# A change to a kernel

A Trainium2 kernel in raw Bass. Each change is traced through the code before it is run; then its result is given, and at the end why.

## The inputs

From the reference program:

~~~python
D_MODEL = 1024
BATCH = 1
SEQ = 512
DEPTH = 1
CHUNK = 64
Q_BLOCK = 128
SB_HEADS = 8
SB_HD = 64
SB_DIM = SB_HEADS * SB_HD
ML_HEADS = 4
ML_HD = 128
ML_DIM = ML_HEADS * ML_HD
CONV_W = 4
MEM_LEN = 256
MEM_HEADS = 4
MEM_HD = 128
MEM_DIM = MEM_HEADS * MEM_HD
N_BRANCH = 3
N_KEYS = 128
N_EXPERTS = N_KEYS * N_KEYS
PEER_HEADS = 8
PEER_QDIM = 256
PEER_HALF = PEER_QDIM // 2
PEER_TOPK = 16
PEER_BLOCK = 128
EPS = 1e-6
IN_COLS = 3 * SB_DIM + 3 * ML_DIM + 2 * ML_HEADS + ML_DIM + MEM_DIM + N_BRANCH * D_MODEL
kernel_name = "hybrid_stickbreak_mlstm_memxattn_peer"
_drawn_inputs = setup_inputs
def setup_inputs(seed: int = 0) -> dict:
    key = jax.random.key(seed)
    ks = jax.random.split(key, 26)
    def nrm(k, shape, scale):
        return jax.random.normal(k, shape, jnp.float32) * scale
    L = DEPTH
    return {
        "x": nrm(ks[0], (BATCH, SEQ, D_MODEL), 1.0),
        "mem": nrm(ks[1], (BATCH, MEM_LEN, D_MODEL), 1.0),
        "g_mix": 1.0 + nrm(ks[2], (L, D_MODEL), 0.1),
        "w_in": nrm(ks[3], (L, D_MODEL, IN_COLS), D_MODEL ** -0.5),
        "b_igate": nrm(ks[4], (L, ML_HEADS), 0.1),
        "b_fgate": 3.0 + nrm(ks[5], (L, ML_HEADS), 0.5),
        "conv_w": nrm(ks[6], (L, CONV_W, 2 * ML_DIM), 0.5),
        "conv_b": nrm(ks[7], (L, 2 * ML_DIM), 0.02),
        "ml_norm_g": 1.0 + nrm(ks[8], (L, ML_HD), 0.1),
        "mem_norm_g": 1.0 + nrm(ks[9], (L, D_MODEL), 0.1),
        "w_mem_kv": nrm(ks[10], (L, D_MODEL, 2 * MEM_DIM), D_MODEL ** -0.5),
        "q_norm_g": 1.0 + nrm(ks[11], (L, MEM_HD), 0.1),
        "k_norm_g": 1.0 + nrm(ks[12], (L, MEM_HD), 0.1),
        "w_sb_o": nrm(ks[13], (L, SB_DIM, D_MODEL), SB_DIM ** -0.5),
        "w_ml_o": nrm(ks[14], (L, ML_DIM, D_MODEL), ML_DIM ** -0.5),
        "w_mem_o": nrm(ks[15], (L, MEM_DIM, D_MODEL), MEM_DIM ** -0.5),
        "b_gate": nrm(ks[16], (L, N_BRANCH * D_MODEL), 0.1),
        "w_out": nrm(ks[17], (L, D_MODEL, D_MODEL), D_MODEL ** -0.5),
        "g_ffn": 1.0 + nrm(ks[18], (L, D_MODEL), 0.1),
        "w_peer_q": nrm(ks[19], (L, D_MODEL, PEER_HEADS * PEER_QDIM), D_MODEL ** -0.5),
        "peer_k1": nrm(ks[20], (L, PEER_HEADS, N_KEYS, PEER_HALF), PEER_HALF ** -0.5),
        "peer_k2": nrm(ks[21], (L, PEER_HEADS, N_KEYS, PEER_HALF), PEER_HALF ** -0.5),
        "peer_u": nrm(ks[22], (L, N_EXPERTS, D_MODEL), D_MODEL ** -0.5),
        "peer_v": nrm(ks[23], (L, N_EXPERTS, D_MODEL), 0.5),
    }
def setup_inputs(seed=0):
    import zlib
    import numpy as np
    out = dict(_drawn_inputs(seed))
    spreads = {}
    factors = {'b_igate': 64.0, 'conv_b': 3.348, 'q_norm_g': 3.16, 'k_norm_g': 3.259}
    for name, (base, spread) in spreads.items():
        noise = np.random.default_rng([zlib.crc32(name.encode()), seed]).standard_normal(out[name].shape)
        drawn = base * np.exp(spread * noise) if base else spread * noise
        out[name] = __import__('jax').numpy.asarray(drawn.astype(out[name].dtype))
    for name, factor in factors.items():
        out[name] = (out[name] * factor).astype(out[name].dtype)
    return out
~~~

## The kernel

This version passes the check below. Parts that the changes do not touch are left out, as marked.

~~~python
from contextlib import ExitStack
import concourse.bass as bass
import numpy as np
from concourse import mybir
F32 = mybir.dt.float32
F32R = mybir.dt.float32r
BF16 = mybir.dt.bfloat16
U32 = mybir.dt.uint32
ALU = mybir.AluOpType
ACT = mybir.ActivationFunctionType
AX = mybir.AxisListType
P = 128
T = 512
TT = T // P
D = 1024
KD = D // P
# ... lines 17 to 21 left out
HD = 128
BANK = 512
CAUSAL_AT = [0, 512, 1024, 896]
CAUSAL = 1280
EPS = 1e-6
HD_SCALE = HD ** -0.5
# ... lines 28 to 38 left out
RING, N_PRE = 0, NKEYS
# ... lines 40 to 44 left out
SPREAD = 128.0
KEEP = 1.0 - 1.0 / SPREAD
I_T, I_IF, I_N, I_KV, I_G, I_BR, I_OUT, I_PQ = 0, 16, 17, 33, 41, 65, 77, 85
ITEMS = 101
# ... lines 49 to 54 left out
DVE_LOW = (0, I_IF + 1) + tuple(I_KV + d for d in (1, 2, 4, 5, 7, 8, 10, 11)) + (I_PQ - 1,)
# ... lines 56 to 66 left out
C_MIX, C_MEM, C_FFN, C_BGATE, C_CONVW, C_CONVB, C_MLG, C_QG, C_KG, NCOLS = 0, 8, 16, 24, 48, 80, 88, 89, 90, 91
def at_least(eng, sem, value):
    if isinstance(value, int) and value <= 0:
        return
    eng.wait_ge(sem, value)
def build(nc, A, out, gates_dram, pre_dram, acts_dram):
    ctx = ExitStack()
    with ctx:
        def sb(name, cols, dt=F32, rows=P):
            return ctx.enter_context(nc.sbuf_tensor(name, [rows, cols], dt))
        def sem(name):
            return ctx.enter_context(nc.semaphore(name))
# ... lines 79 to 82 left out
        eps_col = sb("eps_col", 1)
        cols = sb("cols", NCOLS)
        qg_scaled = sb("qg_scaled", 1)
        bif = sb("bif", 2, rows=4)
        sums = sb("sums", 64)
        roots = sb("roots", 64)
        rstd = sb("rstd", 64)
# ... lines 90 to 93 left out
        def carve(name, at, size, dt=F32):
            assert at + size <= STORE, (name, at + size)
            with ExitStack() as held:
                if at:
                    held.enter_context(nc.sbuf_tensor("before_" + name, [P, at], F32))
                place[name] = held.enter_context(nc.sbuf_tensor(name, [P, size], dt))
            return place[name][:, :]
        def carve_r(name, at, size):
            return carve(name, at, size, F32R)
# ... lines 103 to 137 left out
        x_again = carve("x_again", 26624, 4096)
        y_r = carve_r("y_r", 30720, 12288)
# ... lines 140 to 149 stand in the diff
        qryT = carve("qryT", 26624, 2048)
        keysT = carve("keysT", 28672, 2048)
# ... lines 152 to 169 left out
        mems3 = mems.rearrange("p (t d) -> p t d", d=D)
        def parts(x, k, t):
            return x.rearrange("p (w k t) -> p w k t", w=2, k=k, t=t)
        xr4 = parts(xT_r, KD, T)
        mr4 = parts(memT_r, KD, MEM)
# ... lines 175 to 181 stand in the diff
        projT3 = projT.rearrange("p (g t) -> p g t", t=T)
        mergedT3 = mergedT.rearrange("p (g t) -> p g t", t=T)
# ... lines 184 to 206 left out
        r_abs, r_f, r_lf, r_b, r_a, r_max, r_m, r_zero = (row(n) for n in range(8))
        r_all3 = r_all.rearrange("p (h t) -> p h t", t=T)
        S_X, S_Q, S_K, S_ML, S_H = 0, 6, 22, 30, 46
# ... lines 210 to 226 left out
        lists = [Lists(0), Lists(1)]
        x2 = x_two.rearrange("p (k t) -> p k t", t=T)
        vr = vraw.rearrange("p (s c) -> p s c", c=D)
        u2 = [u.rearrange("p (w c) -> p w c", w=2) for u in u_pairs]
# ... lines 231 to 242 left out
        ps = ctx.enter_context(nc.psum_tensor("ps", [P, 8 * BANK], F32))
        def bank(b, n=1):
            return ps[:, b * BANK:(b + n) * BANK]
# ... lines 246 to 252 stand in the diff
        mem_in = sem("mem_in")
# ... lines 254 to 264 stand in the diff
        pre_back = [sem(f"pre_back{s}") for s in range(4)]
# ... lines 266 to 272 stand in the diff
        rest_made, keep_summed = sem("rest_made"), sem("keep_summed")
        suffix_done, a_ready, y_done, y_out = sem("suffix_done"), sem("a_ready"), sem("y_done"), sem("y_out")
# ... lines 275 to 278 left out
            sem("ml_squared"), sem("ml_rooted"), sem("ml_normed"), sem("mlT_done"), sem("mlT_out"))
        qkT_done, qkT_out = sem("qkT_done"), sem("qkT_out")
# ... lines 281 to 288 stand in the diff
        oh_ready, e2_ready, gate_done, gate_out = sem("oh_ready"), sem("e2_ready"), sem("gate_done"), sem("gate_out")
# ... lines 290 to 295 left out
        x2_made = sem("x2_made")
# ... lines 297 to 315 left out
        def _(pool):
# ... lines 317 to 337 left out
            def low_ws(base, count):
                def four(o, m):
                    for q in range(m):
                        n = base + q
                        pool.wait_ge(w_hi_ready, o * 4 + n)
                        pool.tensor_tensor(wr4[:, n % 2, 1, :], raw3[:, n % 4, :], wr4[:, n % 2, 0, :].bitcast(F32),
                                           ALU.subtract).then_inc(w_lo_ready, 1)
                if count >= 4:
                    with pool.Fori(0, count // 4) as o:
                        four(o, 4)
                if count % 4:
                    four(count // 4, count % 4)
            pool.wait_ge(w_in[1], 16)
            pool.wait_ge(w_lo_dve, 1)
            pool.tensor_copy(wr4[:, 1, 0, :], raw3[:, 1, :]).then_inc(w_one_hi, 1)
            pool.wait_ge(w_one_hi, 1)
            pool.tensor_tensor(wr4[:, 1, 1, :], raw3[:, 1, :], wr4[:, 1, 0, :].bitcast(F32),
                               ALU.subtract).then_inc(w_lo_ready, 1)
            low_ws(2, I_IF - 2)
            pool.wait_ge(w_hi_ready, I_IF)
            raw_k = raw3[:, I_IF % 4, :].rearrange("p (k c) -> p k c", c=P)
            hi_k = wr4[:, I_IF % 2, 0, :].rearrange("p (k c) -> p k c", c=P)
            for i, done in ((0, if_low), (32, w_lo_ready)):
                pool.tensor_tensor(hi_k[:, :, 64 + i:64 + i + MLH], raw_k[:, :, i:i + MLH],
                                   hi_k[:, :, i:i + MLH].bitcast(F32), ALU.subtract).then_inc(done, 1)
            low_ws(I_IF + 2, I_KV - 1 - I_IF)
            for n in (I_KV + 3, I_KV + 6, I_KV + 9):
                low_ws(n, 1)
            low_ws(I_KV + 12, I_G + 6 - I_KV)
            for h in range(MLH):
# ... lines 368 to 376 stand in the diff
            for n in range(N_TOP):
                pool.wait_ge(u_hi, n + 1)
                pool.tensor_tensor(u2[n % 4][:, 1, :], u_raw[n % 4], u2[n % 4][:, 0, :].bitcast(F32),
                                   ALU.subtract).then_inc(u_lo, 1)
        @block.sync
        def _(sp):
            for i in range(TT):
                sp.dma_start(xs3[:, i, :], A["x"][i * P:(i + 1) * P, :]).then_inc(x_in[i], 16)
            def load_item(n, s, skip=0, made_by_dve=1):
                wait_low_w(sp, n - 4, made_by_dve)
                w = weights_of(n) if isinstance(n, int) else n + skip
                sp.dma_start(raw3[:, s, :], A["w"][w]).then_inc(w_in[s], 16)
            load_item(0, 0)
            sp.dma_start(cols[:, :], A["cols"]).then_inc(params_in, 16)
# ... lines 391 to 394 left out
            sp.dma_start(wf_raw.rearrange("p (k c) -> p k c", c=MLH),
                         A["w"][I_IF + 1].rearrange("p (k c) -> p k c", c=P)[:, :, 0:MLH]).then_inc(if_in, 16)
            for n in range(4, 8):
                load_item(n, n % 4)
            with sp.Fori(2, I_IF // 4) as i:
                for s in range(4):
                    load_item(i * 4 + s, s)
            for n in range(I_IF, I_IF + 8):
                load_item(n, n % 4)
            with sp.Fori((I_IF + 8) // 4, (I_KV - 1) // 4) as i:
# ... lines 405 to 420 stand in the diff
            sp.wait_ge(my_done, NH)
# ... lines 422 to 432 left out
            def load_items(first, last, made_by_dve):
                with sp.Fori((first - I_OUT) // 4, (last - I_OUT) // 4) as i:
                    for s in range(4):
                        load_item(i * 4 + (I_OUT + s), (I_OUT + s) % 4, 1, made_by_dve)
            load_items(I_OUT, I_PQ, MIX_LOW)
            for n in range(I_PQ, I_PQ + 4):
# ... lines 439 to 445 stand in the diff
                sp.dma_start(u_raw[s], A["u"][n]).then_inc(u_in[s], 16)
            def load_v(n, s):
                at_least(sp, v_lo, n - 3)
# ... lines 449 to 457 left out
            def load_act(n, s):
                at_least(sp, w_full, n - 3)
                sp.dma_start(ai3[:, s, :], acts_dram[n]).then_inc(act_back[s], 16)
            sp.wait_ge(item_done, I_OUT)
            for n in range(2):
                load_u(n, n)
            sp.wait_ge(hT_done, KD)
            for n in range(2, 4):
                load_u(n, n)
            def spill(n, s):
                sp.wait_ge(gelu_done, n + 1)
                sp.dma_start(acts_dram[n], as3[:, s, :]).then_inc(act_stored[s], 16)
# ... lines 470 to 523 left out
            for h in range(2):
                c_ = slice(h * BANK, (h + 1) * BANK)
# ... lines 526 to 529 left out
        def _(pe):
            def turn(dst, src, rows_=P):
                return pe.transpose(dst, src, ident[0:rows_, 0:rows_])
            def take_item(n, made_by_dve=1):
                wait_low_w(pe, n, made_by_dve)
            def first_item(n, act, high, low, turn_last):
                pe.wait_ge(w_hi_ready, max(n, 1))
                for k in range(KD + 1):
                    if k == 2:
                        pe.wait_ge(low, 1)
                        turn_last()
                    if k < KD:
                        pe.wait_ge(high, k + 1)
                        pe.matmul(bank(0), wr4[:, n % 2, 0, k * P:(k + 1) * P], act[:, 0, k, :],
                                  start=k == 0, stop=False)
                        if k == 0:
                            take_item(n)
                        pe.matmul(bank(0), wr4[:, n % 2, 1, k * P:(k + 1) * P], act[:, 0, k, :],
                                  start=False, stop=False)
                    if k:
                        pe.wait_ge(low, k)
                        ins = pe.matmul(bank(0), wr4[:, n % 2, 0, (k - 1) * P:k * P], act[:, 1, k - 1, :],
                                        start=False, stop=k == KD)
                ins.then_inc(item_done, 1)
# ... lines 554 to 650 left out
            def half(h):
# ... lines 652 to 769 left out
            def branch(b):
                pe.wait_ge(y_lo, b + 1)
                for i in range(4):
# ... lines 773 to 778 left out
                    for e in range(2):
                        for k in range(4):
                            for ww, wa in PARTS:
                                at = (wa * 4 + k) * T
                                act = y_r[:, at:at + T] if isinstance(b, int) else y_r[:, bass.ds(b * 8 * T + at, T)]
                                ins = pe.matmul(bank(b0 + e), wr4[:, n % 2, ww, (e * 4 + k) * P:(e * 4 + k + 1) * P],
                                                act, start=k == 0 and ww + wa == 0, stop=k == 3 and ww == 1)
                    ins.then_inc(item_done, 1)
# ... lines 787 to 798 stand in the diff
                    for ww, wa in PARTS:
                        ins = pe.matmul(bank(4 + t), gr4[:, wa, 2 * j + k, t * P:(t + 1) * P],
                                        wr4[:, n % 2, ww, k * BANK:(k + 1) * BANK],
                                        start=False, stop=j == 3 and k == 1 and ww == 1, skip_group_check=True)
# ... lines 803 to 806 left out
            take_item(I_PQ - 1)
            out_part(3, 0).then_inc(out_tile, 1)
# ... lines 809 to 836 stand in the diff
                for t in range(TT):
# ... lines 838 to 840 left out
                ins.then_inc(score_done, 1)
# ... lines 842 to 849 stand in the diff
                    key_scores(g, g)
            for n in range(4, 16):
                pe.wait_ge(pq_out, n - 3)
                t_item(I_PQ + n, (I_PQ + n) % 2, n % 4, hr4)
# ... lines 854 to 862 left out
            def up(n, s, first=0, last=16):
                for i in range(first, last):
                    k, w = i // 2, i % 2
# ... lines 866 to 872 stand in the diff
            def down(s, q, start=False, stop=False):
# ... lines 874 to 887 left out
            pe.wait_ge(x2_made, KD)
# ... lines 889 to 940 left out
        def _(act):
            steps = [0]
            def link(ins):
                steps[0] += 1
                ins.then_inc(act_step, 1)
                act.wait_ge(act_step, steps[0])
# ... lines 947 to 954 left out
            def root_x(i):
                act.activation(roots[:, i:i + 1], sums[:, i:i + 1], ACT.Sqrt, bias=eps_col[:, :],
                               scale=1.0 / D).then_inc(rooted, 1)
# ... lines 958 to 967 left out
            def mem_norm():
# ... lines 969 to 971 left out
                act.activation(roots[:, TT:S_Q], sums[:, TT:S_Q], ACT.Sqrt, bias=eps_col[:, :],
                               scale=1.0 / D).then_inc(rooted, 1)
            def high_w(n, q):
                act.wait_ge(w_in[q], (n // 4 + 1) * 16 if isinstance(n, int) else n * 4 + (16 - 4 * q))
                at_least(act, item_done, n - 1)
                act.activation(wr4[:, q % 2, 0, :], raw3[:, q, :], ACT.Copy).then_inc(w_hi_ready, 1)
            high_w(0, 0)
            act.wait_ge(params_in, 32)
            for k in range(KD):
                act.wait_ge(turned, k + 1)
                act.activation(xr4[:, 0, k, :], block_bank(k), ACT.Copy,
                               scale=cols[:, C_MIX + k:C_MIX + k + 1]).then_inc(xT_hi, 1)
# ... lines 984 to 1023 left out
            act.activation(roots[:, S_Q:S_ML], sums[:, S_Q:S_ML], ACT.Sqrt, bias=eps_col[:, :],
                           scale=1.0 / HD).then_inc(qk_rooted, 1)
# ... lines 1026 to 1069 left out
            act.activation(roots[:, S_ML:S_H], sums[:, S_ML:S_H], ACT.Sqrt, bias=eps_col[:, :],
                           scale=1.0 / HD).then_inc(ml_rooted, 1)
# ... lines 1072 to 1081 left out
            def mem_exp(h):
                act.wait_ge(mmax_ready, h + 1)
                at_least(act, mpT_done, h - 1)
                for t in range(TT):
                    at = (h % 2) * 2 * BANK + t * MEM
                    d = 8 + (h % 2) * 4 + t
                    ins = act.activation(probs[h % 2][:, t * MEM:(t + 1) * MEM], ps[:, at:at + MEM], ACT.Exp,
                                         bias=den[:, (h % 2) * 4 + t:(h % 2) * 4 + t + 1], accum_out=den[:, d:d + 1])
# ... lines 1090 to 1102 left out
            for h in range(MLH):
                act.wait_ge(mlT_done, h + 1)
                act.activation(yT[1][:, h, :], bank(h), ACT.Copy, scale=cols[:, C_MLG:C_MLG + 1]).then_inc(mlT_out, 1)
            act.wait_ge(mlT_out, MLH)
            act.activation(y_r[:, 4096:6144], y_mlT, ACT.Copy).then_inc(y_hi, 1)
            act.wait_ge(my_out, NH)
            act.wait_ge(y_lo, 2)
            act.activation(y_r[:, 8192:10240], y_memT, ACT.Copy).then_inc(y_hi, 1)
# ... lines 1111 to 1113 left out
            def merged_hi(q):
                act.wait_ge(gated, 10 + 2 * q)
                act.activation(merged_r[:, q * D:(q + 1) * D], mergedT[:, q * D:(q + 1) * D], ACT.Copy).then_inc(m_hi, 1)
# ... lines 1117 to 1125 left out
            def square_h(b, t):
                c_ = S_H + 4 * (1 - b) + t
# ... lines 1128 to 1153 stand in the diff
                act.activation(sc3[:, s % 2, :], bank(4 + s % 2), ACT.Copy).then_inc(score_out, 1)
            def high_u(n, s):
                act.wait_ge(u_in[s], (n - s) * 4 + 16 if isinstance(n, int) else n * 4 + (16 - 4 * s))
                at_least(act, u_done, n - 3)
                act.activation(u2[s][:, 0, :], u_raw[s], ACT.Copy, scale=KEEP).then_inc(u_hi, 1)
            def query(n):
                act.wait_ge(item_done, I_PQ + n + 1)
                at_least(act, score_done, n - 3)
                act.activation(qryT3[:, n % 4, :], bank(n % 4), ACT.Copy).then_inc(pq_out, 1)
                if n < 14:
                    high_w(I_PQ + n + 2, (I_PQ + n + 2) % 4)
                if n == 14:
# ... lines 1166 to 1171 stand in the diff
                    act.wait_ge(act_stored[s], (n - s) * 4 if isinstance(n, int) else n * 4 - 4 * s)
                act.activation(as3[:, s, :], bank(s % 2), ACT.Gelu).then_inc(gelu_done, 1)
            for n in range(16):
                query(n)
            act.wait_ge(item_done, ITEMS)
            high_u(1, 1)
# ... lines 1178 to 1184 stand in the diff
                if n < N_TOP - 1:
                    high_u(n + 3, (n + 3) % 4)
                if n in EXP_AFTER:
                    gate_exp(EXP_AFTER.index(n))
            def gate_copy(g, i):
                act.wait_ge(gate_done, g + 1)
                act.activation(stage4[:, i // 4 % 2, :, (i % 4) * GT:(i % 4 + 1) * GT],
                               bank(2 + 2 * (i % 4 % 3), 2).rearrange("p (q k) -> p k q", k=NKEYS),
                               ACT.Copy).then_inc(gate_out, 1)
# ... lines 1194 to 1231 left out
        def _(dve):
            steps = [0]
            def link(ins):
                steps[0] += 1
                ins.then_inc(dve_step, 1)
                dve.wait_ge(dve_step, steps[0])
            dve.wait_ge(const_made, 4)
            dve.tensor_tensor(rest_r, neg_ones[:, :], neg_tri[:, :], ALU.subtract).then_inc(rest_made, 1)
            dve.wait_ge(x_in[1], 16)
            dve.scalar_tensor_tensor(out=work[:, D:2 * D], in0=xs3[:, 1, :], scalar=1.0, in1=xs3[:, 1, :], op0=ALU.mult,
                                     op1=ALU.mult, accum_out=sums[:, 1:2]).then_inc(squared, 1)
            def low_w(n):
                dve.wait_ge(w_hi_ready, max(n, 1))
                dve.tensor_tensor(wr4[:, n % 2, 1, :], raw3[:, n % 4, :], wr4[:, n % 2, 0, :].bitcast(F32),
                                  ALU.subtract).then_inc(w_lo_dve, 1)
            for i in range(TT):
                dve.wait_ge(rooted, i + 1)
                link(dve.reciprocal(rstd[:, i:i + 1], roots[:, i:i + 1]))
# ... lines 1250 to 1256 stand in the diff
                                         in1=xr4[:, 0, k, :].bitcast(F32), op0=ALU.mult,
                                         op1=ALU.subtract).then_inc(xT_out, 1)
            dve.wait_ge(rooted, TT + 1)
            link(dve.reciprocal(rstd[:, TT:S_Q], roots[:, TT:S_Q]))
            for i in range(MT):
                dve.tensor_scalar(mems3[:, i, :], mems3[:, i, :], rstd[:, TT + i:TT + i + 1], None,
                                  ALU.mult).then_inc(scaled, 1)
            for k in range(KD):
                g_ = cols[:, C_MEM + k:C_MEM + k + 1]
                dve.wait_ge(turned, KD + k // 2 * 2 + 2)
                src = bank(4 + k // 2)[:, k % 2 * MEM:(k % 2 + 1) * MEM]
                dve.tensor_scalar(mr4[:, 0, k, :], src, g_, None, ALU.mult).then_inc(memT_hi, 1)
                dve.wait_ge(memT_hi, k + 1)
                dve.scalar_tensor_tensor(out=mr4[:, 1, k, :], in0=src, scalar=g_,
                                         in1=mr4[:, 0, k, :].bitcast(F32), op0=ALU.mult,
                                         op1=ALU.subtract).then_inc(memT_out, 1)
            def conv(g):
# ... lines 1274 to 1284 left out
                ins.then_inc(conv_done, 1)
# ... lines 1286 to 1350 left out
            dve.tensor_tensor(k_, k_, spread(rstd[:, S_K:S_ML], 8, HD), ALU.mult).then_inc(qk_normed, 1)
# ... lines 1352 to 1354 left out
            def keep(h):
                dve.wait_ge(ln_ready, h + 1)
                dve.scalar_tensor_tensor(out=lk[h % 2], in0=region(h % 2), scalar=0.0, in1=lk[h % 2],
                                         op0=ALU.max, op1=ALU.add).then_inc(keep_ready, 1)
# ... lines 1359 to 1368 left out
            def low_part(h):
                dve.wait_ge(keep_hi, h + 1)
                dve.tensor_tensor(lkr[1][h % 2], lk[h % 2], lkr[0][h % 2].bitcast(F32), ALU.subtract).then_inc(keep_lo, 1)
            def take_y(p):
                dve.wait_ge(y_done, p + 1)
# ... lines 1374 to 1380 stand in the diff
                    ins = dve.tensor_scalar(ew[h][:, CAUSAL_AT[kt]:CAUSAL_AT[kt] + T - kt * P],
                                            r_all3[:, h, kt * P:T],
                                            key_cols[:, kt * 4 + h:kt * 4 + h + 1], 0.0, ALU.subtract, ALU.max)
# ... lines 1384 to 1404 left out
            def weigh(h):
                dve.wait_ge(e_masked, h + 1)
                dve.wait_ge(s_ready, h + 1)
                dve.scalar_tensor_tensor(out=ew[h], in0=region(h % 2), scalar=HD_SCALE, in1=ew[h],
                                         op0=ALU.mult, op1=ALU.mult).then_inc(w_ready, 1)
# ... lines 1410 to 1469 left out
            for b in (1, 2):
                dve.wait_ge(y_hi, b + 1)
                dve.tensor_tensor(y_r[:, b * 4096 + 2048:(b + 1) * 4096], (y_sbT, y_mlT, y_memT)[b],
                                  y_r[:, b * 4096:b * 4096 + 2048].bitcast(F32), ALU.subtract).then_inc(y_lo, 1)
            def gate_branch(b, i):
                dve.wait_ge(item_done, b * 4 + (I_BR + i + 1))
                dve.wait_ge(sig_done, b * 4 + (i + 1))
                for e in range(2):
                    g = 2 * i + e
                    g_ = gate_s3[:, i, e * T:(e + 1) * T]
                    dve.tensor_tensor(mergedT3[:, g, :] if b == 0 else g_, bank(g), g_, ALU.mult).then_inc(br_used, 1)
                if b == 0:
                    return
                for e in range(2):
                    g = 2 * i + e
                    g_, m_ = gate_s3[:, i, e * T:(e + 1) * T], mergedT3[:, g, :]
                    dve.wait_ge(br_used, b * 8 + (g + 1))
                    dve.tensor_tensor(m_, m_, g_, ALU.add).then_inc(gated, 1)
            def merged_lo(q):
                dve.wait_ge(m_hi, q + 1)
                dve.tensor_tensor(merged_r[:, 4096 + q * D:4096 + (q + 1) * D], mergedT[:, q * D:(q + 1) * D],
                                  merged_r[:, q * D:(q + 1) * D].bitcast(F32), ALU.subtract).then_inc(m_lo, 1)
# ... lines 1492 to 1499 left out
            dve.wait_ge(xa_in, 16)
# ... lines 1501 to 1519 stand in the diff
                    dve.wait_ge(out_tile, t + 1)
# ... lines 1521 to 1541 stand in the diff
                    return x[:, g * width:(g + 1) * width]
                for g in range(n):
# ... lines 1544 to 1587 left out
            def finish_lists(t):
# ... lines 1589 to 1596 left out
                dve.wait_ge(cand_exp, t + 1)
# ... lines 1598 to 1600 left out
                dve.tensor_tensor(L.out[:, 2, :].rearrange("p (h r) -> p h r", r=TOPK), e_, spread(g_rec, PH, TOPK),
                                  ALU.mult).then_inc(list_ready, 1)
            def take_lists(t):
                c_ = slice(t * P, (t + 1) * P)
                dve.wait_ge(list_turned, t + 1)
                dve.tensor_copy(e_bf[:, 0:2, c_], bank(2)[:, 0:2 * P].rearrange("p (n t) -> p n t", t=P))
                link(dve.tensor_copy(e_bf[:, 2, c_], bank(2)[:, 2 * P:3 * P]))
                dve.tensor_tensor(e_bf[:, 3, c_], bank(2)[:, 2 * P:3 * P], e_bf[:, 2, c_],
# ... lines 1609 to 1614 stand in the diff
                if t >= 1:
                    finish_lists(t - 1)
# ... lines 1617 to 1623 left out
            def one_hots(g, i):
# ... lines 1625 to 1636 left out
                dve.tensor_tensor(oh_tiles[3 * s + 2], oh_spare, rows_of(3), ALU.mult).then_inc(oh_ready, 1)
            def low_u(n, s):
                dve.wait_ge(u_hi, n + 1)
                dve.tensor_tensor(u2[s][:, 1, :], u_raw[s], u2[s][:, 0, :].bitcast(F32),
                                  ALU.subtract).then_inc(u_lo_dve, 1)
# ... lines 1642 to 1691 left out
            for h in range(2):
                c_ = slice(h * BANK, (h + 1) * BANK)
# ... lines 1694 to 1696 left out
def layouts(I):
    def f(n):
        return np.asarray(I[n])
    def cols(v):
# ... lines 1701 to 1732 left out
def kernel(**inputs):
# ... lines 1734 to 1742 left out
    acts_dram = nc.dram_tensor("acts_out", (N_PRE - RING, P, T), F32, kind="Internal").ap()
# ... lines 1744 to 1746 left out
~~~

## The check

Each version is built for the chip and then run in the instruction-level simulator with its race detector on. The run must end, and the outputs must be finite and agree with the reference within bounds. A version can fail by a data race, a semaphore race, a deadlock, NaN or inf, wrong values, a read of memory that it has not written, or a refusal by the build. The simulator fills memory that was never written with NaN and refuses most reads of bytes that still belong to an earlier tile.

## Change 1, to the kernel above

~~~diff
--- before.py
+++ after.py
@@ -140,10 +140,14 @@
         gate_s = carve("gate_s", 45072, 4096)
         merged_r = carve_r("merged_r", 30720, 8192)
         h_res = carve("h_res", 0, 4096)
-        hT_r = carve_r("hT_r", 4096, 8192)
+        hT_r = carve_r("hT_r", 38912, 8192)
+        hn_r = carve_r("hn_r", 4096, 4096)
         x_two = carve_r("x_two", 34816, 4096)
-        h_scaled = carve("h_scaled", 22528, 4096)
-        junk = carve("junk", 43008, 1024)
+        rstd_h = carve("rstd_h", 34304, T)
+        rstd_q = carve("rstd_q", 48128, T)
+        junk = carve("junk", 47104, 1024)
+        h_sum = carve("h_sum", 48128, 2 * T)
+        h_wide = carve("h_wide", 49152, 4 * T)
         u_raw = [carve(f"uraw{s}", at, 1024) for s, at in enumerate((12288, 13312, 22528, 23552))]
         u_pairs = [carve_r(f"u_r{s}", at, 2048) for s, at in enumerate((24576, 10240, 18432, 20480))]
         act_stage = carve("act_stage", 8192, 2048)
@@ -175,7 +179,9 @@
         gr4 = parts(merged_r, KD, T)
         hr4 = parts(hT_r, KD, T)
         h3 = h_res.rearrange("p (t d) -> p t d", d=D)
-        hs3 = h_scaled.rearrange("p (t d) -> p t d", d=D)
+        hn3 = hn_r.rearrange("p (k t) -> p k t", t=T)
+        hs3 = h_sum.rearrange("p (s t) -> p s t", t=T)
+        hw3 = h_wide.rearrange("p (s t) -> p s t", t=T)
         xa3 = x_again.rearrange("p (t d) -> p t d", d=D)
         raw3 = w_raw.rearrange("p (s c) -> p s c", c=D)
         wr4 = w_r.rearrange("p (s w c) -> p s w c", s=2, w=2)
@@ -246,7 +252,7 @@
         def block_bank(k):
             return bank(k + 1 if k < KD - 1 else 1)
         const_set, const_made = sem("const_set"), sem("const_made")
-        max_out, max_in, if_in, f_row = sem("max_out"), sem("max_in"), sem("if_in"), sem("f_row")
+        row_out, row_in, if_in, f_row = sem("row_out"), sem("row_in"), sem("if_in"), sem("f_row")
         if_low, f_sum = sem("if_low"), sem("f_sum")
         params_in, keys_in, xa_in = sem("params_in"), sem("keys_in"), sem("xa_in")
         x_in = [sem(f"x_in{i}") for i in range(TT)]
@@ -254,11 +260,11 @@
         squared, rooted, scaled = sem("squared"), sem("rooted"), sem("scaled")
         turned, xT_hi, xT_out, memT_hi, memT_out = (
             sem("turned"), sem("xT_hi"), sem("xT_out"), sem("memT_hi"), sem("memT_out"))
-        act_step, dve_step, pool_step = sem("act_step"), sem("dve_step"), sem("pool_step")
+        act_step, dve_step = sem("act_step"), sem("dve_step")
         w_in = [sem(f"w_in{s}") for s in range(4)]
         w_hi_ready, w_lo_ready, item_done = sem("w_hi_ready"), sem("w_lo_ready"), sem("item_done")
         w_lo_dve, w_one_hi = sem("w_lo_dve"), sem("w_one_hi")
-        h_half, h_biased = sem("h_half"), sem("h_biased")
+        h_squared, h_rstd = sem("h_squared"), sem("h_rstd")
         proj_out, n_out, pq_out, h_out, out_tile = sem("proj_out"), sem("n_out"), sem("pq_out"), sem("h_out"), sem("out_tile")
         pre_out, sig_done, br_used, gated = sem("pre_out"), sem("sig_done"), sem("br_used"), sem("gated")
         pre_stored = [sem(f"pre_stored{s}") for s in range(2)]
@@ -266,7 +272,7 @@
         y_hi, y_lo, m_hi, m_lo = sem("y_hi"), sem("y_lo"), sem("m_hi"), sem("m_lo")
         if_ln = sem("if_ln")
         rows_made, thr_made, cols_turned, cols_out = sem("rows_made"), sem("thr_made"), sem("cols_turned"), sem("cols_out")
-        q_scaled, conv_done, silu_done, sig_o = sem("q_scaled"), sem("conv_done"), sem("silu_done"), sem("sig_o")
+        conv_done, silu_done, sig_o = sem("conv_done"), sem("silu_done"), sem("sig_o")
         qk_squared, qk_rooted, qk_normed = sem("qk_squared"), sem("qk_rooted"), sem("qk_normed")
         z_ready, ln_ready, keep_ready = sem("z_ready"), sem("ln_ready"), sem("keep_ready")
         sb_consts, keep_hi, keep_lo = sem("sb_consts"), sem("keep_hi"), sem("keep_lo")
@@ -281,8 +287,8 @@
         ms_ready, mmax_ready, mexp_ready, mp_ready, mpT_done, mpT_out, my_done, my_out = (
             sem("ms_ready"), sem("mmax_ready"), sem("mexp_ready"), sem("mp_ready"), sem("mpT_done"),
             sem("mpT_out"), sem("my_done"), sem("my_out"))
-        h_rooted, h_normed, hT_done, hT_hi, hT_out = (
-            sem("h_rooted"), sem("h_normed"), sem("hT_done"), sem("hT_hi"), sem("hT_out"))
+        h_rooted, h_widened, hn_made, hT_done, hT_hi, hT_out = (
+            sem("h_rooted"), sem("h_widened"), sem("hn_made"), sem("hT_done"), sem("hT_hi"), sem("hT_out"))
         score_done, score_out, score_used = sem("score_done"), sem("score_out"), sem("score_used")
         cand_top, cand_exp, list_ready, list_turned, list_out = (
             sem("cand_top"), sem("cand_exp"), sem("list_ready"), sem("list_turned"), sem("list_out"))
@@ -368,9 +374,7 @@
                 pool.wait_ge(e_ready, h + 1)
                 keep_causal(ew[h], e_masked)
             low_ws(I_G + 18, I_PQ - 1 - I_G - 18)
-            low_ws(I_PQ, 1)
-            pool.wait_ge(h_normed, 2 * TT)
-            low_ws(I_PQ + 1, ITEMS - I_PQ - 1)
+            low_ws(I_PQ, ITEMS - I_PQ)
             pool.wait_ge(w_lo_ready, ITEMS - len(DVE_LOW))
             pool.iota(iota3, pattern=[[1, NKEYS], [0, PAIR]], base=0, channel_multiplier=0,
                       allow_small_or_imprecise_dtypes=True).then_inc(const_made, 1)
@@ -405,16 +409,16 @@
                 for s in range(4):
                     load_item(i * 4 + s, s, 1, 2)
             sp.wait_ge(rows_made, 1)
-            sp.dma_start(acts_dram[0, 0:4, :], r_max).then_inc(max_out, 16)
+            sp.dma_start(acts_dram[0, 0:4, :], r_max).then_inc(row_out, 16)
             loaded = I_KV - 1
             for m in range(24):
                 while loaded <= gate_at(m) + 4:
                     load_item(loaded, loaded % 4)
                     loaded += 1
                 if m == 1:
-                    sp.wait_ge(max_out, 16)
+                    sp.wait_ge(row_out, 16)
                     sp.dma_start(r_all, acts_dram[0, 0:4, :].rearrange("h t -> (h t)").partition_broadcast(P)
-                                 ).then_inc(max_in, 16)
+                                 ).then_inc(row_in, 16)
                 sp.wait_ge(pre_out, m + 1)
                 sp.dma_start(pre_dram[m // 2, :, (m % 2) * T:(m % 2 + 1) * T],
                              pre_stage[:, (m % 2) * T:(m % 2 + 1) * T]).then_inc(pre_stored[m % 2], 16)
@@ -439,7 +443,14 @@
                 load_item(n, n % 4)
             sp.wait_ge(h_out, 2 * TT)
             sp.dma_start(keysT3, A["keysT"]).then_inc(keys_in, 16)
-            load_items(I_PQ + 4, ITEMS, len(DVE_LOW))
+            load_item(I_PQ + 4, (I_PQ + 4) % 4)
+            sp.wait_ge(h_rstd, 1)
+            sp.dma_start(acts_dram[2, 0, :].rearrange("(p t) -> p t", p=P), rstd[:, S_H:S_H + TT]).then_inc(row_out, 16)
+            sp.wait_ge(row_out, 32)
+            sp.dma_start(rstd_q, acts_dram[2, 0, :].partition_broadcast(P)).then_inc(row_in, 16)
+            for n in range(I_PQ + 5, I_PQ + 8):
+                load_item(n, n % 4)
+            load_items(I_PQ + 8, ITEMS, len(DVE_LOW))
             def load_u(n, s):
                 if not isinstance(n, int) or n >= 4:
                     wait_low_u(sp, n - 4)
@@ -787,12 +798,27 @@
             branch(0)
             with pe.Fori(1, 3) as b:
                 branch(b)
+            def h_bank(k):
+                return bank(k if k < 4 else k - 3)
+            def turn_block(t, k):
+                ins = turn(h_bank(k)[:, t * P:(t + 1) * P], h3[:, t, k * P:(k + 1) * P])
+                if t == TT - 1:
+                    ins.then_inc(hT_done, 1)
+            def turn_second(t):
+                pe.wait_ge(h_out, TT + t + 1)
+                for k in range(4, KD):
+                    turn_block(t, k)
             for b in range(2):
                 pe.wait_ge(br_used, 20 + 4 * b)
                 for j in range(4):
                     n = I_OUT + 4 * b + j
                     if n < I_PQ - 2:
                         n_item(n, n % 2, j, 4 * b, gr4, TT, landed=m_lo if b == 0 else None)
+                    if n == I_OUT + 4:
+                        pe.wait_ge(h_out, TT)
+                        for k in range(4):
+                            for t in range(TT):
+                                turn_block(t, k)
             def out_part(j, t):
                 n = I_OUT + 4 + j
                 for k in range(2):
@@ -809,28 +835,32 @@
             out_part(3, 1).then_inc(out_tile, 1)
             out_part(2, 2)
             out_part(2, 3).then_inc(item_done, 1)
+            pe.wait_ge(hT_out, 4)
+            turn_second(0)
+            turn_second(1)
             out_part(3, 2).then_inc(out_tile, 1)
             out_part(3, 3).then_inc(item_done, 1)
-            def turn_block(t, k):
-                ins = turn(block_bank(k)[:, t * P:(t + 1) * P], hs3[:, t, k * P:(k + 1) * P])
-                if t == TT - 1:
-                    ins.then_inc(hT_done, 1)
-            def turn_h(t, half):
-                pe.wait_ge(h_normed, 2 * t + half + 1)
-                for k in range(4 * half, min(4 * half + 4, KD - 1)):
-                    if t == 0 and k >= 3:
-                        pe.wait_ge(h_out, TT + k - 2)
-                    turn_block(t, k)
-            def last_h():
-                for t in range(TT):
-                    turn_block(t, KD - 1)
-            turn_h(0, 0)
-            turn_h(1, 0)
-            turn_h(0, 1)
-            turn_h(1, 1)
-            for t in range(2, TT):
-                turn_h(t, 0)
-                turn_h(t, 1)
+            def query_part(k, ww, wa):
+                return pe.matmul(bank(0), wr4[:, I_PQ % 2, ww, k * P:(k + 1) * P], hr4[:, wa, k, :],
+                                 start=k + ww + wa == 0, stop=k + wa == KD)
+            pe.wait_ge(w_hi_ready, I_PQ)
+            for k in range(4):
+                query_part(k, 0, 0)
+                query_part(k, 0, 1)
+            turn_second(2)
+            turn_second(3)
+            take_item(I_PQ)
+            for k in range(4):
+                query_part(k, 1, 0)
+            for k in range(4, KD + 1):
+                if k < KD:
+                    pe.wait_ge(hT_hi, k + 1)
+                    query_part(k, 0, 0)
+                    query_part(k, 1, 0)
+                if k > 4:
+                    pe.wait_ge(hT_out, k)
+                    ins = query_part(k - 1, 0, 1)
+            ins.then_inc(item_done, 1)
             def key_scores(g, s):
                 pe.wait_ge(pq_out, g + 1)
                 at_least(pe, score_out, g - 1)
@@ -842,8 +872,6 @@
             for n in range(4):
                 if n:
                     t_item(I_PQ + n, (I_PQ + n) % 2, n, hr4)
-                else:
-                    first_item(I_PQ, hr4, hT_hi, hT_out, last_h)
                 if n == 1:
                     pe.wait_ge(keys_in, 16)
                 for g in SCORES_AFTER.get(n, ()):
@@ -866,7 +894,7 @@
                     if i == 0:
                         wait_low_u(pe, n)
                         at_least(pe, gelu_done, n - 1)
-                    ins = pe.matmul(bank(s % 2), u2[s][:, w, k * P:(k + 1) * P], x2[:, k, :] if w else hr4[:, 0, k, :],
+                    ins = pe.matmul(bank(s % 2), u2[s][:, w, k * P:(k + 1) * P], x2[:, k, :] if w else hn3[:, k, :],
                                     start=i == 0, stop=i == 15, skip_group_check=True)
                 if last == 16:
                     ins.then_inc(u_done, 1)
@@ -1128,26 +1156,31 @@
                 act.wait_ge(h_out, b * TT + t + 1)
                 return act.activation(junk[:, 0:BANK], h3[:, t, b * BANK:(b + 1) * BANK], ACT.Square,
                                       accum_out=sums[:, c_:c_ + 1])
+            def high_h(k):
+                act.wait_ge(hT_done, k + 1)
+                act.activation(hr4[:, 0, k, :], bank(k if k < 4 else k - 3), ACT.Copy,
+                               scale=cols[:, C_FFN + k:C_FFN + k + 1]).then_inc(hT_hi, 1)
             for n in range(I_OUT + 2, I_PQ):
                 high_w(n, n % 4)
+                if n == I_OUT + 5:
+                    for t in range(TT):
+                        link(square_h(0, t))
                 if n == I_OUT + 6:
-                    for t in range(TT - 1):
-                        link(square_h(0, t))
-                    square_h(0, TT - 1).then_inc(h_half, 1)
+                    for k in range(4):
+                        high_h(k)
                     link(act.activation(roots[:, 60:61], eps_col[:, :], ACT.Sqrt))
-            act.wait_ge(h_biased, 1)
-            for t in range(TT):
-                c_ = slice(S_H + t, S_H + t + 1)
-                link(square_h(1, t))
-                act.activation(roots[:, c_], sums[:, c_], ACT.Sqrt, bias=sums[:, S_H + 8 + t:S_H + 9 + t],
-                               scale=1.0 / D).then_inc(h_rooted, 1)
-                if t == 1:
-                    high_w(I_PQ, I_PQ % 4)
+            high_w(I_PQ, I_PQ % 4)
+            link(square_h(1, 0))
+            square_h(1, 1).then_inc(h_squared, 1)
             high_w(I_PQ + 1, (I_PQ + 1) % 4)
-            for k in range(KD):
-                act.wait_ge(hT_done, k + 1)
-                g_ = cols[:, C_FFN + k:C_FFN + k + 1]
-                act.activation(hr4[:, 0, k, :], block_bank(k), ACT.Copy, scale=g_).then_inc(hT_hi, 1)
+            act.wait_ge(h_squared, 2)
+            act.activation(roots[:, S_H:S_H + TT], sums[:, S_H:S_H + TT], ACT.Sqrt, bias=eps_col[:, :],
+                           scale=1.0 / D).then_inc(h_rooted, 1)
+            for k in range(4, KD):
+                high_h(k)
+            def high_hn(k):
+                act.wait_ge(h_widened, k + 1)
+                act.activation(hn3[:, k, :], hw3[:, k % 4, :], ACT.Copy, scale=1.0 / SPREAD).then_inc(hn_made, 1)
             def score_copy(g, s):
                 act.wait_ge(score_done, g + 1)
                 at_least(act, score_used, g - 1)
@@ -1166,6 +1199,9 @@
                     high_u(0, 0)
                 for g in SCORES_AFTER.get(n, ()):
                     score_copy(g, g)
+                if n < KD // 2:
+                    high_hn(2 * n)
+                    high_hn(2 * n + 1)
             def gelu(n, s):
                 act.wait_ge(u_done, n + 1)
                 if not isinstance(n, int) or n >= 4:
@@ -1178,7 +1214,8 @@
             score_copy(15, 15)
             def gate_exp(t):
                 act.wait_ge(cand_top, t + 1)
-                act.activation(lists[t % 2].gate, lists[t % 2].gate, ACT.Exp).then_inc(cand_exp, 1)
+                act.activation(lists[t % 2].gate, lists[t % 2].gate, ACT.Exp,
+                               scale=rstd[:, S_H + t:S_H + t + 1]).then_inc(cand_exp, 1)
             high_u(2, 2)
             for n in range(N_TOP):
                 gelu(n, n % 4)
@@ -1250,7 +1287,7 @@
                 dve.tensor_scalar(xs3[:, i, :], xs3[:, i, :], rstd[:, i:i + 1], None, ALU.mult).then_inc(scaled, 1)
             low_w(0)
             dve.wait_ge(params_in, 32)
-            dve.tensor_scalar(qg_scaled[:, :], cols[:, C_QG:C_QG + 1], HD_SCALE, None, ALU.mult).then_inc(q_scaled, 1)
+            dve.tensor_scalar(qg_scaled[:, :], cols[:, C_QG:C_QG + 1], HD_SCALE, None, ALU.mult)
             for k in range(KD):
                 dve.wait_ge(xT_hi, k + 1)
                 dve.scalar_tensor_tensor(out=xr4[:, 1, k, :], in0=block_bank(k), scalar=cols[:, C_MIX + k:C_MIX + k + 1],
@@ -1374,7 +1411,7 @@
                 dve.tensor_copy(yT[0][:, p, :], bank(6)).then_inc(y_out, 1)
             def decay(h):
                 if h == 0:
-                    dve.wait_ge(max_in, 16)
+                    dve.wait_ge(row_in, 16)
                     dve.wait_ge(cols_out, 1)
                 dve.wait_ge(*((suffix_done, SBH - 1 + h) if h < 2 else (y_done, PAIRS)))
                 for kt in range(TT):
@@ -1501,19 +1538,16 @@
             def add_x(b, t):
                 c_ = slice(b * BANK, (b + 1) * BANK)
                 dve.tensor_tensor(h3[:, t, c_], bank(4 * b + t), xa3[:, t, c_], ALU.add).then_inc(h_out, 1)
-            def norm_h(t):
-                c_ = slice(S_H + t, S_H + t + 1)
-                dve.wait_ge(h_rooted, t + 1)
-                link(dve.reciprocal(rstd[:, c_], roots[:, c_]))
-                for b in range(2):
-                    half = slice(b * BANK, (b + 1) * BANK)
-                    dve.tensor_scalar(hs3[:, t, half], h3[:, t, half], rstd[:, c_], None, ALU.mult).then_inc(h_normed, 1)
+            def low_h(k):
+                dve.wait_ge(hT_hi, k + 1)
+                dve.scalar_tensor_tensor(out=hr4[:, 1, k, :], in0=bank(k if k < 4 else k - 3),
+                                         scalar=cols[:, C_FFN + k:C_FFN + k + 1], in1=hr4[:, 0, k, :].bitcast(F32),
+                                         op0=ALU.mult, op1=ALU.subtract).then_inc(hT_out, 1)
             dve.wait_ge(item_done, I_OUT + 4)
             for t in range(TT):
                 add_x(0, t)
-            dve.wait_ge(h_half, 1)
-            dve.tensor_scalar(sums[:, S_H + 8:S_H + 12], sums[:, S_H + 4:S_H + 8], 1.0 / D, EPS, ALU.mult,
-                              ALU.add).then_inc(h_biased, 1)
+            for k in range(4):
+                low_h(k)
             low_w(I_PQ - 1)
             for t in range(TT):
                 if t < TT - 1:
@@ -1521,21 +1555,39 @@
                 else:
                     dve.wait_ge(item_done, I_OUT + 8)
                 add_x(1, t)
-                if t == 1:
-                    norm_h(0)
-                    norm_h(1)
-            norm_h(2)
-            norm_h(3)
-            for k in range(KD):
-                g_ = cols[:, C_FFN + k:C_FFN + k + 1]
-                dve.wait_ge(hT_hi, k + 1)
-                dve.scalar_tensor_tensor(out=hr4[:, 1, k, :], in0=block_bank(k), scalar=g_, in1=hr4[:, 0, k, :].bitcast(F32),
-                                         op0=ALU.mult, op1=ALU.subtract).then_inc(hT_out, 1)
-            for k in range(KD):
-                dve.wait_ge(hT_out, k + 1)
-                dve.scalar_tensor_tensor(out=x2[:, k, :], in0=hr4[:, 1, k, :].bitcast(F32), scalar=SPREAD,
-                                         in1=hr4[:, 0, k, :].bitcast(F32), op0=ALU.mult,
-                                         op1=ALU.add).then_inc(x2_made, 1)
+            for t in range(2, TT):
+                dve.wait_ge(h_out, TT + t + 1)
+                h_ = h3[:, t, BANK:D]
+                ins = dve.scalar_tensor_tensor(out=junk[:, BANK:D], in0=h_, scalar=1.0, in1=h_, op0=ALU.mult, op1=ALU.mult,
+                                               accum_out=sums[:, S_H + t:S_H + t + 1])
+                link(ins)
+            dve.wait_ge(h_squared, 1)
+            dve.tensor_tensor(sums[:, S_H:S_H + TT], sums[:, S_H:S_H + TT], sums[:, S_H + TT:S_H + 2 * TT],
+                              ALU.add).then_inc(h_squared, 1)
+            dve.wait_ge(h_rooted, 1)
+            dve.reciprocal(rstd[:, S_H:S_H + TT], roots[:, S_H:S_H + TT]).then_inc(h_rstd, 1)
+            for k in range(4, KD):
+                low_h(k)
+            dve.wait_ge(row_in, 32)
+            link(dve.tensor_copy(rstd_h.rearrange("q (t p) -> q t p", p=P), rstd_q.rearrange("q (p t) -> q t p", p=P)))
+            def widen(k):
+                dve.wait_ge(hT_out, k + 2)
+                at_least(dve, h_widened, k)
+                at_least(dve, x2_made, k - 2)
+                for i in (k, k + 1):
+                    ins = dve.tensor_tensor(hs3[:, i % 2, :], hr4[:, 0, i, :].bitcast(F32), hr4[:, 1, i, :].bitcast(F32),
+                                            ALU.add)
+                link(ins)
+                for i in (k, k + 1):
+                    dve.scalar_tensor_tensor(out=hw3[:, i % 4, :], in0=hs3[:, i % 2, :], scalar=SPREAD, in1=rstd_h,
+                                             op0=ALU.mult, op1=ALU.mult).then_inc(h_widened, 1)
+            def second_of(k):
+                for i in (k, k + 1):
+                    dve.wait_ge(hn_made, i + 1)
+                    dve.scalar_tensor_tensor(out=x2[:, i, :], in0=hn3[:, i, :].bitcast(F32), scalar=1.0 - SPREAD,
+                                             in1=hw3[:, i % 4, :], op0=ALU.mult, op1=ALU.add).then_inc(x2_made, 1)
+            widen(0)
+            widen(2)
             def top16(vals, idx, width, src, src2):
                 n = len(vals)
                 def at(x, g):
@@ -1609,6 +1661,10 @@
                                   ALU.subtract).then_inc(list_out, 1)
             for g in range(2 * PH):
                 first_lists(g)
+                if g < 4:
+                    second_of(2 * g)
+                if g < 2:
+                    widen(2 * g + 4)
             dve.wait_ge(score_used, 2 * PH)
             for t in range(TT):
                 second_lists(t)
~~~

### Trace

1. Hunks in order.
   - Map: `hT_r` moves to 38912–47104, `hn_r` is 4096–8192, `h_scaled` goes. `rstd_h` is 34304–34816, `rstd_q` 48128–48640, `junk` 47104–48128, `h_sum` 48128–49152, `h_wide` 49152–51200.
   - Views: `hs3` is two slots of 512, `hw3` four, `hn3` eight.
   - Semaphores: `max_*` becomes `row_*`; `h_squared`, `h_rstd`, `h_widened`, `hn_made` are new; `q_scaled`, `pool_step`, `h_half`, `h_biased`, `h_normed` go.
   - Pool: one `low_ws(I_PQ, 16)` without the `h_normed` wait.
   - SP: item 89, the rstd round trip through `acts_dram[2]`, items 90–92, then a loop from 93.
   - PE: raw `h3` is transposed in halves into banks 0–3, then 1–4; query 0 is split into parts; `up` reads `hn3`.
   - ACT: `high_h`, two squares, one Sqrt, `high_hn`, rstd as scale in `gate_exp`.
   - DVE: `low_h`, squares for t=2,3, reciprocal, `widen`, `second_of`.

2. Do the first-half transposes overwrite live PSUM? After item 81 (`n == I_OUT + 4`) PE runs `pe.wait_ge(h_out, TT)`, so the four `add_x(0, t)` reads of banks 0–3 are finished. The b=1 outputs go to banks 4–7. The k loop is outermost, so `hT_done` reaches k+1 when bank k holds all four token blocks. `high_h(k)` waits k+1 and `low_h(k)` waits `hT_hi` k+1, so ACT and DVE never read one bank together.

3. Second half: k=4..7 gives banks 1..4. Banks 1–3 are freed by `pe.wait_ge(hT_out, 4)`. Bank 4 holds tile 0 of b=1; `turn_second(0)` waits `h_out` 5, which `add_x(1, 0)` raises after reading it. The source `h3[:, 0, 512:]` was written by the same add. t=3 waits `h_out` 8, and its increments give `hT_done` 5,6,7,8 in k order. Remaining out parts use banks 6 and 7.

4. Could the new order deadlock? ACT: `high_w(83)` needs `item_done` 82, which item 81 gives. `high_h(0..3)` needs the transposes PE issues right after it. `high_w(84)` needs 83, given by item 82. DVE finishes `low_h(0..3)` and then `low_w(84)`, on which PE's `take_item(84)` waits. PE's wait for `hT_out` 4 is therefore met. `high_w(85)` needs 84, given by `out_part(2, 3)` before that wait. `high_w(86)` needs 85, from `out_part(3, 3)`, which is behind only `turn_second(0)` and `(1)`, needing `h_out` 5 and 6 from `out_tile` 1 and 2. No cycle appears.

5. Query 0. `query_part(0,0,0)` alone starts the group in bank 0, and bank 0 was emptied by `hT_out` 4. For k<4 all three products are made, the low weights after `take_item(I_PQ)`. For k=4..7 the hi activation is waited with k+1; for k=5..8 part (k-1,0,1) waits `hT_out` k. 24 products result, with stop at k=7, wa=1. Transposes in between touch banks 1–4 only, so they do not clear bank 0's bits; the Trainium skill's PSUM page says a clear covers only the output's own bank. Item 86 uses bank 1 after PE has seen `hT_out` 8. The count is right.

6. Squares. `square_h(0,t)` fills sums 50..53 and `square_h(1,t)` 46,47; DVE fills 48,49 with `link`. DVE waits `h_squared` 1, which only ACT can raise, since DVE's own increment comes later. ACT waits 2. The `junk` halves differ: ACT uses 0–511, DVE 512–1023. The Sqrt gets mean plus eps, and the reciprocal follows `h_rooted` 1. These reads have semaphores, as the skill's Vector page requires for a statistic used next.

7. Overlap with `gate_s` (45072–49168). `junk`, `rstd_q`, `h_sum`, 16 columns of `h_wide`, and the low half of `hT_r` from k=4 lie in it. Its last reader is the multiply and add in `gate_branch`; `merged_hi` waits `gated`, and out items depend on `m_lo`, so `h_out` 1 lies after every gate read. `hT_r` hi over `y_r` 38912–43008: PE's branch 2 precedes the transposes. `rstd_h` is `merged_r` hi, k=7, and `x_two` is its low half; DVE has waited `item_done` I_OUT+8=85 before writing either.

8. Row trip. The DRAM write puts rstd[p,t] at p*4+t; SP waits `row_out` 32, then broadcasts. The first 16 of each counter had already been waited. DVE waits `row_in` 32 and copies `(p t)` to `(t p)`, giving rstd_h[t*128+p], which matches token order in hr4. `link` completes that copy before `widen(0)` overwrites 48128 through `hs3[:, 0]`. Later `spill(2)` follows `gelu_done`, which follows `x2_made`, which follows `row_in`; the DRAM slot is safe.

9. Rings. `widen(0)`: hs slots 0,1, hw 0,1. `widen(2)`: waits `h_widened` 2, hw 2,3. `second_of(0)` waits `hn_made` 1,2. `widen(4)` waits `h_widened` 4 and `x2_made` 2, so ACT and DVE are finished with hw 0,1. `widen(6)` comes after `second_of(2)`, with `x2_made` 4. `second_of(4)` and `(6)` end the series. All eight x2 blocks are made, and PE waits `x2_made` KD, which also covers `hn_made`.

10. Does ACT stall in `high_hn`? At n=2 it wants `h_widened` 5, hence `first_lists(0)`; at n=3 it wants 7, hence `first_lists(1)`. Score copies precede `high_hn` in each trip. `SCORES_AFTER` is left out; PE's `keys_in` wait at n=1 and the tail `score_copy(15, 15)` fit a schedule giving scores 0..2 by n=3. `keysT` is loaded before SP waits `h_rstd`, so it cannot be held by that wait.

11. SP loads: 89, 90–92 by integer like 85–88 before them; `load_items(I_PQ + 8, ITEMS, ...)` gives i=4,5, items 93–100. Sixteen query items in all. Slot reuse still passes `wait_low_w`. Pool's removed `h_normed` wait guarded no byte that `low_ws` touches; `w_hi_ready` carries the order.

12. Values. Let x be the normalised h. hw=128x, hn=round(x), x2=(1-128)hn+128x = hn+128(x-hn), the same form as the former hi + 128·lo. Queries are now unnormalised; a positive factor per token leaves top-16 choices alone, and scores are linear. `gate_exp` multiplies by rstd[:, S_H+t], token-per-partition, before Exp, restoring the softmax. rstd is complete because `cand_top` comes later on DVE.

13. `q_scaled` removal: no wait on it is removed in the diff, so no order is lost. `hn_r` 4096–8192 keeps clear of `act_stage` 8192 and u pair 1 at 10240. The carves of `Lists`, scores and `STORE` are left out; whether 51200 fits and whether any of them lies in 38912–51200 is not shown.

14. Weighing: no printed line breaks order, bytes or values. The riskiest new access is `hs3[:, 0]` over `rstd_q`, closed by the `link` around the `rstd_h` copy; next is bank 4 in `turn_second(0)`, closed by `h_out` TT+1. The remaining doubt is unseen placement. The version is expected to pass.

Verdict before the run: it passes the check (chance of passing: 80 in 100).

### Result

The version passed the check. It also gave the right result on a Trainium2 chip.

## Why change 1 passed

A near version failed with a data race:

~~~text
RaceCondition: Single-core race (core 0)
WRITE(h_sum) without proper synchronization with prior op READ(h_sum) which is DVE instruction #314, but this WRITE is only synchronized with DVE instructions through #313.
Prior Instruction I-9729 : DVE TensorScalarPtr wait:S[dve_step]>=67 out=[dt.float32@h_wide_set:[[2048, 128], [1, 512]]] in=[dt.float32@h_sum_set:[[1024, 128], [1, 512]], 128, dt.float32@rstd_h_set:[[512, 128], [1, 512]]] op0=AluOpType.mult reverse0=False op1=AluOpType.mult reverse1=False apply_transpose=False is_tensor_scalar_addr=False is_scalar_tensor_tensor=True is_tensor_tensor_scan=False negate_second_output=False  update:S[h_widened]++1
[cut]
~~~

From that version to this one:

~~~diff
--- before.py
+++ after.py
@@ -1573,4 +1573,6 @@
             def widen(k):
                 dve.wait_ge(hT_out, k + 2)
+                at_least(dve, h_widened, k)
+                at_least(dve, x2_made, k - 2)
                 for i in (k, k + 1):
                     ins = dve.tensor_tensor(hs3[:, i % 2, :], hr4[:, 0, i, :].bitcast(F32), hr4[:, 1, i, :].bitcast(F32),
~~~

`h_sum` has only two slots and `h_wide` four, so `widen` reuses bytes that earlier DVE instructions read. The easiest break is `widen(2)`. Its first `tensor_tensor` writes `hs3[:, 0, :]`, which the first `scalar_tensor_tensor` of `widen(0)` reads.

The `link` inside `widen(0)` completes the sums, not the later reads. Those raise `h_widened`, so `at_least(dve, h_widened, k)` waits for 2 at k=2 and covers both slots. At k=4 and k=6 it waits for 4 and 6.

The near version lacked that line. Its message names a write of `h_sum` ordered only through #313, against the read in #314 (I-9729). That read's `h_wide` output and `h_sum` input print no offset, which fits i=0. The pair is likely `widen(2)` against `widen(0)`, since the message cuts off the writer. The deciding rule fits the message: an earlier read on the Vector engine must be ordered by a wait or an explicit drain before the overwrite on the same engine.

The second added line, `at_least(dve, x2_made, k - 2)`, guards `hw3` slots 0,1 at k=4 and 2,3 at k=6 against the reads in `second_of`. A version lacking only that line was not run. ACT's reads of those slots are covered by the `hn_made` waits.

On the chip this version gave the right result. Whether the missing wait would harm a chip was not run.

The trace in hindsight. The forecast was right. Step 9 decided it: "waits `h_widened` 2" at `widen(2)`, and `x2_made` 2 and 4 before the later `h_wide` reuse. It listed "hs slots 0,1" for `widen(0)` but never stated that the `h_widened` wait protects their reuse, the very hazard of the near run. Step 8 treated `h_sum` only against `rstd_q`.

Step 10's score schedule was inferred from left-out `SCORES_AFTER`, and step 13's claim about `q_scaled` and the placement doubt rested on unseen lines. The pass settles for the simulator that the carves fit and that no deadlock occurs; the chip run gave the right values.

To carry over. When a change adds a small ring of scratch slots on the Vector engine, check for each reuse a wait or an explicit drain that covers the last reader, not only the `link` that completed the writer, even when both instructions are on the same engine.
